# A change to a kernel

A Trainium2 kernel in raw Bass. Each change is traced through the code before it is run; then its result is given, and at the end why.

## The inputs

From the reference program:

~~~python
D_MODEL = 1024
BATCH = 1
SEQ = 512
DEPTH = 2
N_A = (DEPTH + 1) // 2
N_B = DEPTH - N_A
GLA_HEADS = 4
QK_DIM = D_MODEL // 2
V_DIM = D_MODEL
DK = QK_DIM // GLA_HEADS
DV = V_DIM // GLA_HEADS
GATE_RANK = 16
GATE_NORMALIZER = 16.0
CHUNK = 64
A_IN_DIM = 2 * QK_DIM + V_DIM + GATE_RANK + V_DIM
SB_HEADS = 16
SB_HEAD_DIM = D_MODEL // SB_HEADS
SB_DIM = SB_HEADS * SB_HEAD_DIM
Q_BLOCK = 128
N_GROUPS = 4
EXPERTS_PER_GROUP = 4
N_EXPERTS = N_GROUPS * EXPERTS_PER_GROUP
TOP_K = 2
D_EXPERT = D_MODEL // 2
RMS_EPS = 1e-6
kernel_name = "yoco_gla_stickbreaking_hmoe"
_drawn_inputs = setup_inputs
def setup_inputs(seed: int = 0) -> dict:
    key = jax.random.key(seed)
    ks = iter(jax.random.split(key, 32))
    f32 = jnp.float32
    def nrm(shape, scale):
        return jax.random.normal(next(ks), shape, f32) * scale
    def gain(shape):
        return 1.0 + 0.01 * jax.random.normal(next(ks), shape, f32)
    D = D_MODEL
    return {
        "x": jax.random.normal(next(ks), (BATCH, SEQ, D), f32),
        "a_norm": gain((N_A, D)),
        "a_w_in": nrm((N_A, D, A_IN_DIM), D ** -0.5),
        "a_w_gk2": nrm((N_A, GATE_RANK, QK_DIM), GATE_RANK ** -0.5),
        "a_b_gk2": nrm((N_A, QK_DIM), 0.01),
        "a_o_norm": gain((N_A, DV)),
        "a_w_out": nrm((N_A, V_DIM, D), V_DIM ** -0.5),
        "kv_norm": gain((D,)),
        "w_kv": nrm((D, 2 * SB_DIM), D ** -0.5),
        "b_norm": gain((N_B, D)),
        "b_w_q": nrm((N_B, D, SB_DIM), D ** -0.5),
        "b_w_out": nrm((N_B, SB_DIM, D), SB_DIM ** -0.5),
        "m_norm": gain((DEPTH, D)),
        "m_w_group": nrm((DEPTH, D, N_GROUPS), D ** -0.5),
        "m_b_group": nrm((DEPTH, N_GROUPS), 0.01),
        "m_w_expert": nrm((DEPTH, D, N_EXPERTS), D ** -0.5),
        "m_b_expert": nrm((DEPTH, N_EXPERTS), 0.01),
        "m_w_gate": nrm((DEPTH, N_EXPERTS, D, D_EXPERT), D ** -0.5),
        "m_w_up": nrm((DEPTH, N_EXPERTS, D, D_EXPERT), D ** -0.5),
        "m_w_down": nrm((DEPTH, N_EXPERTS, D_EXPERT, D), D_EXPERT ** -0.5),
        "final_norm": gain((D,)),
    }
def setup_inputs(seed=0):
    import zlib
    import numpy as np
    out = dict(_drawn_inputs(seed))
    spreads = {}
    factors = {'a_b_gk2': 3.748,
     'kv_norm': 4.57,
     'b_norm': 7.94,
     'm_b_group': 2.79,
     'm_b_expert': 3.998,
     'final_norm': 5.898}
    for name, (base, spread) in spreads.items():
        noise = np.random.default_rng([zlib.crc32(name.encode()), seed]).standard_normal(out[name].shape)
        drawn = base * np.exp(spread * noise) if base else spread * noise
        out[name] = __import__('jax').numpy.asarray(drawn.astype(out[name].dtype))
    for name, factor in factors.items():
        out[name] = (out[name] * factor).astype(out[name].dtype)
    return out
~~~

## The kernel

This version passes the check below. Parts that the changes do not touch are left out, as marked.

~~~python
from contextlib import ExitStack
import concourse.bass as bass
import numpy as np
from concourse import mybir
F32 = mybir.dt.float32
F32R = mybir.dt.float32r
BF16 = mybir.dt.bfloat16
I32 = mybir.dt.int32
U32 = mybir.dt.uint32
ALU = mybir.AluOpType
ACT = mybir.ActivationFunctionType
AX = mybir.AxisListType
P = 128
D = 1024
T = 512
NT = T // P
KT = D // P
EPS = 1e-6
LAYERS = 2
GH, DK, DV, RANK, CHUNK = 4, 128, 256, 16, 64
# ... lines 21 to 25 left out
SH, SD = 16, 64
# ... lines 27 to 30 left out
ZC = 5 * T // 2
NG, EG = 4, 4
NE = NG * EG
F = 512
NR = NG + NE
CAP = 96
MAX_OVER = 10
HALF, REST = 64, CAP - 64
# ... lines 39 to 45 left out
BK = 4
BN = 512
# ... lines 48 to 58 left out
        for ins in instructions:
# ... lines 60 to 62 left out
def trunk(nc, x, a_norm, a_w_in, a_w_gk2, a_b_gk2, a_o_norm, a_w_out, kv_norm, w_kv, b_norm, b_w_q,
          b_w_out, m_norm, m_w_group, m_b_group, m_w_expert, m_b_expert, m_w_gate, m_w_up, m_w_down,
          final_norm, out):
    with ExitStack() as ctx:
# ... lines 67 to 70 left out
        rows = nc.dram_tensor("normed_rows", [T, D], F32).ap()
# ... lines 72 to 77 left out
        with nc.sbuf_tensor("xT_f", [P, 4, BW], F32) as xT_f:
# ... lines 79 to 82 left out
        with nc.sbuf_tensor("w_f", [P, 4, BW], F32) as w_f:
# ... lines 84 to 86 left out
        with nc.sbuf_tensor("s_f", [P, 2 * ZC], F32) as s_f:
# ... lines 88 to 96 left out
        pad = sb("pad", [P, 14336 + DV])
        zeros = sb("zeros", [P, 256])
        ident = sb("ident", [P, P])
        ident_b = sb("ident_b", [P, P], BF16)
        neg_mask = sb("neg_mask", [P, P], BF16)
        before = sb("before", [P, P], BF16)
# ... lines 103 to 123 left out
        def region(start, width):
            return pad[:, start:start + width]
        raw_slots = [raw[:, s, :] for s in range(RAW)]
        hi_slots, lo_slots = ([w[:, s, :] for s in range(SPLIT)] for w in (w_hi, w_lo))
        pair_slots = [t[:, 2 * n:2 * n + 2, :] for t in (raw, w_f, xT_f) for n in range(2)]
        pair_slots.append(xn[:, :, :].rearrange("p (b i) n -> p b (i n)", b=2))
        for layer in range(LAYERS):
            hi_slots.append(pad_r[:, 4096 * layer:4096 * layer + BW])
            lo_slots.append(pad_r[:, 4096 * layer + BW:4096 * layer + 2 * BW])
        qT = region(0, 2048).rearrange("p (h t) -> p h t", h=GH)
        kT = region(2048, 2048).rearrange("p (h t) -> p h t", h=GH)
        kinv = region(4096, 2048).rearrange("p (h t) -> p h t", h=GH)
        gate = region(6144, 2048).rearrange("p (h t) -> p h t", h=GH)
        lrT = pad[0:RANK, 4096:4096 + T]
        wgk2 = pad[0:RANK, 4096 + T:4096 + 2 * T]
        v = region(8192, 4096).rearrange("p (i n) -> p i n", i=NT)
        states = [region(n, 1024).rearrange("p (h e) -> p h e", h=GH) for n in (12288, 13312, 2048, 3072)]
        reset = region(12288, T)
        onorm = region(14336, DV)
        sg = raw[:, 2:4, :].rearrange("p s n -> p (s n)").rearrange("p (i n) -> p i n", i=NT)
        cum = xn[:, 0:2, :].rearrange("p a (b t) -> p (a b) t", b=2)
        kT1 = region(0, 4096).rearrange("p (q t) -> p q t", q=KT)
        qT1 = region(4096, 4096).rearrange("p (q t) -> p q t", q=KT)
        rawf = raw[:, 0:2, :].rearrange("p s n -> p (s n)")
        wt = rawf[:, 0:5 * T]
        zt = [rawf[:, 5 * T:7 * T], rawf[:, 7 * T:8 * T], gain[:, :]]
        L_hi = [pad_r[:, 12288:12288 + 4 * T], s_hi[:, 0:T], xn_r[:, 4 * T:6 * T]]
        L_lo = [xn_r[:, 0:4 * T], s_lo[:, 0:T], xn_r[:, 6 * T:8 * T]]
        xq = region(0, XG * 3 * P * 2).rearrange("p (b n) -> p b n", b=XG)
        xg = pad[0:CAP, 3072:3072 + D]
        sil2, hid2, y2 = region(4096, 3 * P), region(4608, 3 * P), region(5120, 6 * P)
        xe = [s_f[:, ZC * n:ZC * n + KT * CAP].rearrange("p (k c) -> p k c", k=KT) for n in range(2)]
# ... lines 156 to 164 stand in the diff
        xg_hi, xg_lo = (t[:, 0:KT * CAP].rearrange("p (k c) -> p k c", k=KT) for t in (s_hi, s_lo))
        lr_hi, lr_lo = (t[:, 0:KT * RANK].rearrange("p (k c) -> p k c", k=KT) for t in (s_hi, s_lo))
        diag = region(13312 + P, NT * P).rearrange("p (i t) -> p i t", i=NT)
        gain_rows = pad[0:5 * KT, 13312:13312 + P]
        free = [6144]
        def scratch(*shape):
            n = int(np.prod(shape))
            free[0] += n
            t = region(free[0] - n, n)
# ... lines 174 to 176 left out
        lg = region(13312, NT * NR).rearrange("p (i e) -> p i e", i=NT)
        beats = region(13312 + NT * NR, 4 * NT * NR)
# ... lines 179 to 190 left out
        at_row, at_tile = scratch(2 * NT, CAP), scratch(2 * NT, MAX_OVER)
# ... lines 192 to 207 left out
        ps = ctx.enter_context(nc.psum_tensor("ps", [P, 8, 512], F32))
        psf = ps[:, :, :].rearrange("p b n -> p (b n)")
# ... lines 210 to 217 left out
        V = sems("lo_done first_lo dve_chain gains_out qk_out lr_ready ms_ready diag_ready xn_ready xT_lo_done h_half gates_in "
                 "gate_abs gate_cum q_dec k_inv gate_toend k_toend att_out state_done og_ready r_ready hT_half "
                 "group_diff second_diff sel_ready places_ready tokens_ready quads_ready pos_ready last_list combined rstd_ready z_abs L_done L_lo_done oT_lo_done")
        M = sems("gains_tr bc_done blk_used xT_tr lr_done gates_done ktok_tr att_done upd_done inter_done out_half hT_tr logits_done "
# ... lines 222 to 226 left out
        E = expert_sems("first", "x_loaded1 x_loaded2 x_loaded3 x_in h_in")
# ... lines 228 to 237 left out
        ve, se, te, ge = nc.vector, nc.scalar, nc.tensor, nc.gpsimd
# ... lines 239 to 249 left out
        def slot_of(p):
            return p if p <= OWN else (p - 1) % PAIR_SLOTS
        def pair_loads(i):
            return 32 * sum(slot_of(p) == i for p in range(NE * E_BLOCKS // 2))
        def pair_of(layer, p, g=0):
            i = slot_of(p)
            before = pair_loads(i) * layer + (DENSE_LOADS * (layer + 1) if i < 2 or i == OWN else 0)
            n = 0 if p <= OWN else (p - 1) // PAIR_SLOTS
            return raw_loaded[i], before + 32 * (STEPS * E_BLOCKS // 2 // PAIR_SLOTS * g + n + 1)
# ... lines 259 to 302 left out
        def z_of(q, part):
            first = (0, 1024, 2560)[2 * q % 3] if part == 0 else 2048 if part == 1 else (0, 1024, 2560)[(2 * q + 1) % 3]
            return psf[:, first:first + (T if part == 1 else 2 * T)]
        def block_of(part, r, i):
            first = {0: T * r, 1: T * r, 2: 2 * P * r, 3: T * r + 3 * P}[i]
            return slice(first, first + ZW[i])
        PART_OF = [2, 0, 1, 0]
# ... lines 310 to 318 left out
        def last_banks(layer, i):
            first = D * i if layer else D * min(i, 1)
            return psf[:, first:first + D]
        XT = [0, NT, None, 2 * NT]
        def tile_banks(turn, i):
            first = D * (i % 2) + (0 if turn == 1 else 2048)
# ... lines 325 to 341 left out
        def _(sp):
            def load(src, c):
# ... lines 344 to 346 left out
                elif layer:
                    sp.wait_ge(M["blk_used"], L_BLOCKS - 10 + 2 * (n // 2 + 1))
                sp.dma_start(raw_slots[raw_slot(c)].rearrange("p (k n) -> p k n", n=src.shape[2]), src).then_inc(raw_of(c)[0], 16)
            def load_pair(layer, p, blocks, g=0):
                B = blocks_of(layer)
                if p == OWN:
                    sp.wait_ge(A["rows_stored"], 16 * NT * (layer + 1))
                elif p > OWN:
                    sp.wait_ge(M["blk_used"], number(B + 2 * (p - PAIR_SLOTS - (p == OWN + 1)) + 2, g))
                elif p < 2:
                    sp.wait_ge(V["lo_done"], splits(B - 3 + 2 * p))
                else:
                    sp.wait_ge(M["blk_used"], B - 2 if p < 4 else B)
                for n, src in enumerate(blocks):
                    sp.dma_start(pair_slots[slot_of(p)][:, n, :].rearrange("p (k n) -> p k n", n=src.shape[2]),
                                 src).then_inc(pair_of(layer, p)[0], 16)
# ... lines 363 to 376 left out
            for layer in range(LAYERS):
# ... lines 378 to 383 left out
                B = blocks_of(layer)
# ... lines 385 to 408 left out
        def _(act):
            def split(c):
                act.wait_ge(*raw_of(c))
                if used_before_split(c):
                    act.wait_ge(M["blk_used"], used_before_split(c))
                hi, raw_block = hi_slots[split_slot(c)], raw_slots[raw_slot(c)]
                if gain_of(c) is None:
                    se.copy(hi, raw_block).then_inc(A["hi_done"], 1)
# ... lines 417 to 437 left out
            def rsqrt_first(first, last):
                norms[0] += 1
                act.wait_ge(V["ms_ready"], norms[0])
                se.activation(y1[:, first:last], ms[:, first:last], ACT.Ln).then_inc(A["act_chain"], 1)
                act.wait_ge(A["act_chain"], norms[0])
                se.activation(y0[:, first:last], y1[:, first:last], ACT.Exp, scale=-0.5).then_inc(A["rs_first"], 1)
            def out_tiles(layer):
                def squares(j, first, last, n):
                    act.wait_ge(V["h_half"], h_halves(layer, j, last // BN - 1))
                    se.activation(xn[:, j, first:last], h[:, j, first:last], ACT.Square,
                                  accum_out=ss[:, n:n + 1]).then_inc(A["half_squared"], 1)
                def hT_out(j, width):
# ... lines 450 to 452 left out
                    se.copy(hT[j % 2][:, 0:width], psf[:, 0:width]).then_inc(A["hT_out"], 1)
                def rows_out(j):
                    act.dma_start(rows[j * P:(j + 1) * P, :], xn[:, j, :]).then_inc(A["rows_stored"], 16)
# ... lines 456 to 483 left out
            def tile_hi(turn, i):
                act.wait_ge(M["xT_tr"], XT[turn] + i + 1)
                se.copy(tile_of(xT_hi, i), tile_banks(turn, i).rearrange("p (k t) -> p k t", k=KT)).then_inc(A["xT_hi_done"], 1)
# ... lines 487 to 489 left out
            def panel_out_tokens(p, last_block, dst, func=ACT.Copy):
                act.wait_ge(M["blk_used"], last_block + 1)
# ... lines 492 to 501 left out
            se.copy(lr_hi, lr_raw[:, :, :]).then_inc(A["lr_hi_done"], 1)
# ... lines 503 to 534 left out
            se.copy(gate[:, 0:2, :], ps[:, 0:2, :]).then_inc(A["ktok_out"], 1)
# ... lines 536 to 568 left out
            def silu(S, i, reuse=True):
                if reuse:
                    act.wait_ge(S["mul"], i)
                se.activation(sil, ps[0:CAP, 0, :], ACT.Silu).then_inc(S["silu"], 1)
            def h_hi(S, i, out):
                act.wait_ge(S["h_tr"], i + 1)
                se.copy(out, ps[:, 6, 0:BK * CAP].rearrange("p (k c) -> p k c", k=BK)).then_inc(S["h_hi"], 1)
            def silu_of_parts(i, used, g=0, reuse=True):
                act.wait_ge(M["blk_used"], number(used, g))
                if reuse:
                    act.wait_ge(E["mul"], i)
                se.activation(sil2[:, 0:2 * P], ps[:, 0, 0:2 * P], ACT.Silu)
                se.activation(sil2[:, 2 * P:3 * P], ps[:, 1, 0:P], ACT.Silu).then_inc(E["silu"], 1)
            def y_out_of_parts(i, used, g=0, stored=None):
                act.wait_ge(M["blk_used"], number(used, g))
                if stored is not None:
                    act.wait_ge(E["y_stored"], 16 * Y_STORES * stored)
                se.copy(y2, psf[:, 1024:1024 + D - 2 * P]).then_inc(E["y_out"], 1)
            def y_out(S, i):
                se.copy(y_sb, psf[0:CAP, 1024:2048]).then_inc(S["y_out"], 1)
            def experts(layer):
                B, I = blocks_of(layer), NE * layer
# ... lines 591 to 597 left out
                with act.Fori(0, LOOPS) as g:
                    for k in range(2, 2 + STEPS):
                        step(STEPS * g + (I + 1 + k), B + 4 + E_BLOCKS * k, g)
                step(I + NE - 1, B + LAST, 0)
                S, W = O[layer], OW[layer]
                def tile(j):
# ... lines 604 to 606 left out
                    for b, (kind, half) in enumerate((k, f) for k in "gud" for f in (0, 1)):
                        if b:
                            act.wait_ge(W["lo"], 6 * j + b)
                        src = expert_block(layer, kind, e, half)
# ... lines 611 to 615 left out
                        se.copy(hi_slots[b % SPLIT], over_raw).then_inc(W["hi"], 1)
                        if b == 3:
                            silu(S, j, False)
                            h_hi(S, j, ht_over[0])
                    act.wait_ge(W["used"], 6 * j + 6)
                    y_out(S, j)
                over_loop(act, layer, tile)
                if layer + 1 < LAYERS:
                    split((layer + 1) * L_BLOCKS)
# ... lines 625 to 631 stand in the diff
            se.preload_act_table_set(LN_EXP)
            split(B + 2)
            for i in range(NT):
                tile_hi(3, i)
                squares_of(2, i)
            rsqrt_first(0, NT)
            rstd_row_out(2)
            split(B + 3)
            panel_out_tokens(8, B + 1, v[:, :, 0:BN])
            split(B + 4)
            split(B + 5)
            panel_out_tokens(9, B + 3, v[:, :, BN:2 * BN])
# ... lines 644 to 651 left out
            def weights(q, part):
                if part == 1 and q:
                    act.wait_ge(M["av_done"], q)
                act.wait_ge(M["sums_done"], 3 * q + (2, 1, 3)[part])
                se.activation(wt[:, ZPARTS[part]], z_of(q, part), ACT.Exp).then_inc(A["weights_done"], 1)
            def oT_hi(q):
                act.wait_ge(M["av_done"], q + 1)
                se.copy(xT_hi[:, q, :], ps[:, 7, :]).then_inc(A["oT_hi_done"], 1)
# ... lines 660 to 688 left out
        def _(dve):
# ... lines 690 to 719 left out
            def mean_square(event, first, last):
                dve.wait_ge(A["ssq_done"], NT * (event // 2) + last)
                ve.tensor_scalar(ms[:, first:last], ss[:, first:last], 1.0 / D, EPS, ALU.mult, ALU.add).then_inc(V["ms_ready"], 1)
# ... lines 723 to 725 left out
            def diagonals():
                for i in range(NT):
                    ve.tensor_scalar(diag[:, i, :], ident[:, :], rstd[:, i:i + 1], None, ALU.mult).then_inc(V["diag_ready"], 1)
# ... lines 729 to 737 left out
            def panel_out_features(p, last_block, dst, scale=1.0):
                dve.wait_ge(M["blk_used"], last_block + 1)
# ... lines 740 to 748 left out
            def out_tiles(layer):
                B, squared = blocks_of(layer), (NT + 1) * layer
                ve.memset(beats, 0.0)
                def add(j, half):
                    if j < NT - 1:
                        dve.wait_ge(M["out_half"], out_halves(layer, j, half))
                    else:
                        dve.wait_ge(M["blk_used"], B - 2 + 2 * half)
# ... lines 757 to 765 left out
                for j in range(NT - 1):
# ... lines 767 to 769 left out
                    ve.tensor_scalar(ms[:, j:j + 1], ss[:, j:j + 1], 1.0 / D, EPS, ALU.mult, ALU.add).then_inc(V["ms_ready"], 1)
# ... lines 771 to 782 left out
                ve.tensor_copy(hT[j % 2][:, BN:D], ps[:, 1, :]).then_inc(V["hT_half"], 1)
# ... lines 784 to 904 left out
            def mul(S, i, reuse=True):
# ... lines 906 to 908 left out
                ve.tensor_tensor(hid, sil, ps[0:CAP, 1, :], ALU.mult).then_inc(S["mul"], 1)
            def x_first(layer):
                for f in (0, 1):
                    dve.wait_ge(E["x_tr"], 2 * layer + (f + 1))
                    ins = ve.tensor_copy(xe[0][:, 4 * f:4 * f + 4, :],
                                         ps[:, 4 + f, 0:4 * CAP].rearrange("p (k c) -> p k c", k=4))
                ins.then_inc(E["x_in"], 1)
            def x_in(layer, s, turn, n):
                dve.wait_ge(E[f"x_loaded{s}"], x_loads(layer, s, turn))
                ve.transpose(xe[n].rearrange("p k (g t) -> p g k t", g=GROUPS),
                             xq[:, s, :].rearrange("p (g d k) -> p g k d", g=GROUPS, k=KT)).then_inc(E["x_in"], 1)
            def mul_of_parts(i):
                dve.wait_ge(E["silu"], i + 1)
                if not isinstance(i, int) or i > 0:
                    dve.wait_ge(E["h_in"], i)
                ve.tensor_tensor(hid2[:, 0:2 * P], sil2[:, 0:2 * P], ps[:, 0, 2 * P:4 * P], ALU.mult)
                ve.tensor_tensor(hid2[:, 2 * P:3 * P], sil2[:, 2 * P:3 * P], ps[:, 1, P:2 * P], ALU.mult).then_inc(E["mul"], 1)
            def h_in(i, n):
                dve.wait_ge(E["mul"], i + 1)
                for q in range(4):
                    for t in range(2):
                        at = 2 * (q // 2) + t
                        ve.transpose(he[n][QUAD * q:QUAD * (q + 1), :, QUAD * t:QUAD * (t + 1)],
                                     hid2[QUAD * at:QUAD * (at + 1), P * (q % 2):P * (q % 2 + 1)].rearrange("p (d k) -> p k d", k=BK))
                ve.transpose(he[n][:, :, HALF:CAP], hid2[:, 2 * P:3 * P].rearrange("p (d k) -> p k d", k=BK)).then_inc(E["h_in"], 1)
# ... lines 934 to 937 left out
            def experts(layer):
                B, I = blocks_of(layer), NE * layer
# ... lines 940 to 942 left out
                def step(i, s, turn, n, between=lambda: None, behind=lambda: None):
                    if s is not None:
                        x_in(layer, s, turn, 1 - n)
                    mul_of_parts(i)
                    between()
                    h_in(i, n)
# ... lines 949 to 955 stand in the diff
                with dve.Fori(0, LOOPS) as g:
                    for k in range(2, 2 + STEPS):
                        s, ahead = (k + 2) % XG, (k + 2) // XG
                        step(STEPS * g + (I + 1 + k), s, g + (ahead - (s == 0)), (k + 1) % 2)
                step(I + NE - 1, None, 0, 1)
                S, W = O[layer], OW[layer]
                def tile(j):
                    dve.wait_ge(S["turn"], j + 1)
                    x_lo(S, j)
                    for b in range(6):
# ... lines 966 to 968 left out
                        if b == 3:
                            dve.wait_ge(W["used"], 6 * j + 4)
                            mul(S, j, False)
# ... lines 972 to 976 left out
            tt, ts, red, stt = ve.tensor_tensor, ve.tensor_scalar, ve.tensor_reduce, ve.scalar_tensor_tensor
            def over4(a, n):
                return a.unsqueeze(2).broadcast_to([P, NT, n])
            def ids(c, of, width):
                return tt(ids_b[:, :, c, 0:width], of, token_id[:, c, :].unsqueeze(2).broadcast_to([P, 2 * NT, width]), ALU.mult)
            def tokens_in(bank, first, width):
                link(ve.tensor_copy(token_f[:, 0:width], ps[0:CAP, bank, width:2 * width]))
                tt(token[:, first:first + width], ps[0:CAP, bank, 0:width], token_f[:, 0:width], ALU.add).then_inc(V["tokens_ready"], 1)
            def row_quarter_numbers(layer):
                tt(list_f, ps[0:CAP, 4, 0:NE], token_f[:, 0:NE], ALU.add).then_inc(V["tokens_ready"], 1)
# ... lines 987 to 989 left out
            def router(layer):
                fours = lg.rearrange("p i (q a) -> p (i q) a", a=NG)
                pairs = beats.rearrange("p (q n) -> p q n", n=NG * NG)
# ... lines 993 to 1016 left out
                tt(row_b[:, :, :], index[:, :].unsqueeze(1).broadcast_to([P, 2 * NT, CAP]),
                   rank_k.unsqueeze(2).broadcast_to([P, 2 * NT, CAP]), ALU.is_equal).then_inc(V["places_ready"], 1)
# ... lines 1019 to 1022 left out
                tt(gd, lg[:, :, 0:NG], over4(gm, NG), ALU.subtract).then_inc(V["group_diff"], 1)
                link(red(m12.rearrange("p k i -> p (k i)"), mm, AX.X, ALU.add))
                tt(dd, m12[:, 1, :], m12[:, 0, :], ALU.subtract).then_inc(V["second_diff"], 1)
                dve.wait_ge(M["lists_done"], 3 * layer + 1)
                tokens_in(4, 0, NE)
            def overflow_places(layer):
# ... lines 1029 to 1044 left out
                link(tt(base_k, base_k, o_k, ALU.add))
                link(stt(base_k, base_k, float(NE - 1), e_k, ALU.add, ALU.subtract))
                link(tt(base_k, base_k, step_k, ALU.mult))
                link(tt(tile_k, base_k, e_k, ALU.add))
                link(tt(at_tile, index[:, NE:TILES].unsqueeze(1).broadcast_to([P, 2 * NT, MAX_OVER]),
                        tile_k.unsqueeze(2).broadcast_to([P, 2 * NT, MAX_OVER]), ALU.is_equal),
                     stt(p_k, tile_k, float(CAP), row_k, ALU.mult, ALU.add),
                     tt(over_cmp, ovend.unsqueeze(1).broadcast_to([P, MAX_OVER, NE]),
                        index[:, 0:MAX_OVER].unsqueeze(2).broadcast_to([P, MAX_OVER, NE]), ALU.is_le))
# ... lines 1054 to 1063 left out
            def token_weights(layer):
                dve.wait_ge(A["router_exp"], 2 * layer + 2)
                link(red(gs, gd, AX.X, ALU.add),
                     ts(denom, ex, 1.0, None, ALU.add))
                link(ve.reciprocal(gw, gs),
                     ve.reciprocal(rs, denom))
                link(tt(w12[:, 0, :], rs, gw, ALU.mult))
# ... lines 1071 to 1077 stand in the diff
                        dve.wait_ge(E[f"x_loaded{i}"], outputs_loaded(layer, i))
                    else:
                        dve.wait_ge(V["combined"], added(layer, i, k - 1))
                    if k < 2:
                        ins = ve.scalar_tensor_tensor(h[:, i, :], y_rows[COMBINE.index((i, k))], w12[:, k, i:i + 1], h[:, i, :],
                                                      ALU.mult, ALU.add)
                    else:
                        dve.wait_ge(M["last_done"], NT * layer + i + 1)
                        ins = ve.tensor_tensor(h[:, i, :], h[:, i, :], last_banks(layer, i), ALU.add)
# ... lines 1087 to 1090 left out
            B = L_BLOCKS
# ... lines 1092 to 1176 left out
        def _(pe):
# ... lines 1178 to 1194 left out
            def dense_first(p, c, turn, event, first, between, between_half, behind=lambda i: None):
                def half(j, n):
# ... lines 1197 to 1209 left out
                    if j == NT - 1:
                        ins.then_inc(M["blk_used"], 1)
# ... lines 1212 to 1224 left out
            def dense(p, c, feature_major):
                for n in (0, 1):
# ... lines 1227 to 1240 left out
                    ins.then_inc(M["blk_used"], 1)
            def gains_transposed():
                pe.wait_ge(A["gains_loaded"], 16 * 5)
                te.transpose(ps[:, 7, 0:5 * KT], gain_rows, ident[0:5 * KT, 0:5 * KT]).then_inc(M["gains_tr"], 1)
# ... lines 1245 to 1338 left out
            def out_proj(layer):
                c = L_BLOCKS * layer + 12
                def half(j, n, between=lambda: None):
                    if j >= 2:
                        pe.wait_ge(V["h_half"], h_halves(layer, j - 2, n))
                    for b in (0, 1):
# ... lines 1345 to 1356 left out
                        if j == NT - 1:
                            ins.then_inc(M["blk_used"], 1)
# ... lines 1359 to 1362 left out
                def h_transposed_to(j, ks):
                    pe.wait_ge(V["h_half"], h_halves(layer, j, ks[-1] // BK))
# ... lines 1365 to 1417 left out
            def x_transposed(S, i, loads):
                pe.wait_ge(S["x_loaded0"], loads)
                for f in (0, 1):
                    for k in range(4):
                        ins = te.transpose(ps[:, 4 + f, CAP * k:CAP * (k + 1)],
                                           xg[:, every(KT, 4 * f + k)], ident[0:CAP, 0:CAP])
                    ins.then_inc(S["x_tr"], 1)
            def up_block(which, half, slot, used):
                for kk in range(BK):
                    k = BK * half + kk
                    wide = slice(BN * kk, BN * (kk + 1))
# ... lines 1429 to 1431 left out
            def down_block(half, slot, used, a_hi, a_lo):
                for kk in range(2):
                    k = 2 * half + kk
                    for n in range(2):
                        wide = slice(D * kk + BN * n, D * kk + BN * (n + 1))
# ... lines 1437 to 1439 left out
            def h_transposed(S, i):
                pe.wait_ge(S["mul"], i + 1)
                for k in range(BK):
                    ins = te.transpose(ps[:, 6, CAP * k:CAP * (k + 1)], hid[:, every(BK, k)], ident[0:CAP, 0:CAP])
                ins.then_inc(S["h_tr"], 1)
            def lists(n_lists, bank, width):
                pe.wait_ge(V["places_ready"], n_lists)
                for n in range(2 * NT):
                    ins = te.matmul(ps[0:CAP, bank, 0:2 * width], row_b[:, n, :], ids_b[:, n, :, 0:width],
                                    start=n == 0, stop=n == 2 * NT - 1)
# ... lines 1450 to 1477 stand in the diff
                        pe.wait_ge(E["y_out"], i)
                    pe.wait_ge(*pair_of(layer, p, g))
                    w = pair_slots[slot_of(p)]
                    def h_block(k, kind):
                        return he[m][:, k, HALF * kind:HALF + REST * kind]
# ... lines 1483 to 1499 stand in the diff
                    for n in range(4):
                        ins = te.matmul(ps[QUAD * n:QUAD * (n + 1), 6, NE * group:NE * (group + 1)],
                                        ident[0:CAP, QUAD * group:QUAD * (group + 1)], list_f[:, :],
                                        start=group == 0, stop=True, skip_group_check=True)
                ins.then_inc(M["lists_done"], 1)
                x_transposed(E, layer, x_loads(layer, 0, -1))
                up(I, 0, 0, 0, layer > 0)
                lists(2 * layer + 2, 7, MAX_OVER)
# ... lines 1508 to 1514 stand in the diff
                    up(i, p, (k + 1) % 2, g)
                    down(i - 1, p + 2, k % 2, g)
                for k in range(2):
                    step(0, k)
                last_transposed()
# ... lines 1520 to 1522 left out
                i, p = I + NE - 1, 2 + E_BLOCKS // 2 * (NE - 2)
                up(i, p, 1)
                down(i - 1, p + 2, 0)
                S, W = O[layer], OW[layer]
                def tile(j):
                    pe.wait_ge(E["y_out"], NE * (layer + 1) - 1)
                    pe.wait_ge(E["h_in"], NE * (layer + 1))
# ... lines 1530 to 1532 left out
                    for b in range(6):
                        pe.wait_ge(W["lo"], 6 * j + (b + 1))
                        if b == 4:
                            pe.wait_ge(S["h_lo"], j + 1)
                        if b < 4:
                            up_block(b // 2, b % 2, b % SPLIT, W["used"])
                        else:
                            down_block(b - 4, b % SPLIT, W["used"], *ht_over)
                        if b == 3:
# ... lines 1542 to 1548 stand in the diff
                for i in tiles:
# ... lines 1550 to 1557 stand in the diff
                for i in range(NT):
                    o = ps[:, 5, NE * i:NE * (i + 1)]
                    for j in range(i):
                        te.matmul(o, ones_b[:, :], sel_b[:, j, :], start=j == 0, stop=False)
                    te.matmul(o, before[:, :], sel_b[:, i, :], start=i == 0, stop=True)
                o = ps[:, 5, NE * NT:NE * (NT + 1)]
                for j in range(NT):
                    ins = te.matmul(o, ones_b[:, :], sel_b[:, j, :], start=j == 0, stop=j == NT - 1)
# ... lines 1566 to 1570 left out
            B = L_BLOCKS
# ... lines 1572 to 1586 left out
            def score(q, r, i, first=0, last=T, start=True):
                rows, part = slice(SD * r, SD * (r + 1)), PART_OF[i]
                a = block_of(part, r, i).start
                return te.matmul(z_of(q, part)[:, a + first:a + min(last, ZW[i])], kT1[rows, q, P * i:P * (i + 1)],
                                 qT1[rows, q, P * i + first:min(P * i + last, T)], start=start, stop=True,
                                 skip_group_check=True)
            def mask(q, i, r):
                a = block_of(PART_OF[i], r, i).start
                return te.matmul(z_of(q, PART_OF[i])[:, a:a + P], ident_b[:, :], neg_mask[:, :], start=False, stop=True,
                                 skip_group_check=True)
# ... lines 1597 to 1669 left out
        def _(pool):
# ... lines 1671 to 1680 left out
            select(ident[:, :], ident[:, :], ALU.not_equal, 1.0, -1, 1).then_inc(G["consts"], 1)
# ... lines 1682 to 1716 left out
            ge.tensor_tensor(sg3, sg3, onorm.unsqueeze(1).broadcast_to([P, NT * GH, DV]), ALU.mult).then_inc(G["sg_ready"], 1)
            def experts(layer):
                I = NE * layer
# ... lines 1720 to 1722 left out
                def gather_quarters(i):
                    for group in range(GROUPS):
                        pool.indirect_dma_start(out=xq[:, i % XG, 2 * P * group:2 * P * (group + 1)], out_offset=None, in_=row_quarters,
                                                in_offset=bass.IndirectOffsetOnAxis(ap=quads[:, group, i:i + 1], axis=0)
                                                ).then_inc(E[f"x_loaded{i % XG}"], 16)
# ... lines 1728 to 1737 left out
                def store(S, row):
                    pool.dma_start(table[bass.ds(row, CAP), :], y_sb).then_inc(S["y_stored"], 16)
                def gather_next(i):
                    pool.wait_ge(E["x_in"], I + (i - XG + 1))
# ... lines 1742 to 1744 left out
                for i in range(1, NE):
                    if i + XG + 1 < NE:
                        gather_next(i + XG + 1)
                    pool.wait_ge(E["y_out"], I + i)
                    for n in range(2):
                        pool.dma_start(table[bass.ds((i - 1) * CAP, HALF), D // 2 * n:D // 2 * (n + 1)],
                                       y2[HALF * n:HALF * (n + 1), 0:D // 2]).then_inc(E["y_stored"], 16)
                    for n in range(4):
                        pool.dma_start(table[bass.ds((i - 1) * CAP + HALF, REST), D // 4 * n:D // 4 * (n + 1)],
                                       y2[REST * n:REST * (n + 1), D // 2:D - 2 * P]).then_inc(E["y_stored"], 16)
                pool.wait_ge(E["y_stored"], 16 * Y_STORES * (NE - 1) * (layer + 1))
                pool.wait_ge(E["x_in"], I + NE)
                pool.wait_ge(G["zeroed"], 16 * (MAX_OVER + 1))
                S = O[layer]
                def tile(j):
# ... lines 1760 to 1763 left out
                    pool.wait_ge(S["y_out"], j + 1)
# ... lines 1765 to 1771 left out
                for n, (i, k) in enumerate(COMBINE):
                    pool.indirect_dma_start(out=y_rows[n], out_offset=None, in_=table,
                                            in_offset=bass.IndirectOffsetOnAxis(ap=pos[:, k, i:i + 1], axis=0)).then_inc(E[f"x_loaded{i}"], 16)
# ... lines 1775 to 1810 left out
~~~

## The check

Each version is built for the chip and then run in the instruction-level simulator with its race detector on. The run must end, and the outputs must be finite and agree with the reference within bounds. A version can fail by a data race, a semaphore race, a deadlock, NaN or inf, wrong values, a read of memory that it has not written, or a refusal by the build. The simulator fills memory that was never written with NaN and refuses most reads of bytes that still belong to an earlier tile. The race detector takes semaphore waits and drains, with what follows from them, as order. Queue order serves between TensorE's matmuls and transposes, except in the row-tile case below; on another engine it does not order a compute instruction's write after an earlier compute instruction's read, whatever the distance. It also counts as data races, when nothing orders them, two engines on one PSUM bank and 32-partition quadrant, reads included; two matmuls from different row tiles of one tiling mode into one bank and quadrant; and two Pool instructions in which different Q7 cores both read or both write the same 16 partitions, the cores being counted from each operand's start partition. A wait on an engine's compute instruction covers its earlier compute instructions. Most reads of SBUF or PSUM bytes last written under another tensor's name are refused, padding included.

## Change 1, to the kernel above

~~~diff
--- before.py
+++ after.py
@@ -156,9 +156,11 @@
         he = [s_f[:, n:n + BK * CAP].rearrange("p (k c) -> p k c", k=BK) for n in (ZC + KT * CAP, KT * CAP)]
         sil = pad[0:CAP, 4096:4096 + F]
         hid = pad[0:CAP, 4608:4608 + F]
+        y_last = region(8192, D - 2 * P)
         y_sb = pad[0:CAP, 8192:8192 + D]
         over_raw = region(9728, BW)
-        last_rows = pad[0:CAP, 11776:11776 + T]
+        twice, fourfold = (region(n, NT * P).rearrange("p (i s) -> p i s", i=NT) for n in (9216, 9728))
+        rows_twice, rows_fourfold = region(11776, T), region(13312, T)
         ht_over = [pad_r[:, 12288 + n * BK * CAP:12288 + (n + 1) * BK * CAP].rearrange("p (k c) -> p k c", k=BK) for n in (0, 1)]
         y_rows = [xn[:, i, :] for i in range(NT)] + [region(D * i, D) for i in range(NT)]
         rstd_row = region(12800, T)
@@ -625,7 +627,7 @@
                     split((layer + 1) * L_BLOCKS + 1)
                 act.wait_ge(M["blk_used"], B + NE * E_BLOCKS)
                 act.wait_ge(G["over_ended"], layer + 1)
-                y_out(E, I + NE - 1)
+                se.copy(y_last, psf[:, 1024:1024 + D - 2 * P]).then_inc(E["y_out"], 1)
             out_tiles(0)
             experts(0)
             B = L_BLOCKS
@@ -949,7 +951,8 @@
                     behind()
                 def last_list_out():
                     dve.wait_ge(M["last_tr"], layer + 1)
-                    ve.tensor_copy(last_rows, ps[0:CAP, 7, :]).then_inc(V["last_list"], 1)
+                    ve.tensor_copy(rows_twice, ps[:, 7, :])
+                    ve.tensor_copy(rows_fourfold, ps[:, 6, :]).then_inc(V["last_list"], 1)
                 step(I, 1, 0, 0, lambda: token_places(layer))
                 step(I + 1, 2, 0, 1, behind=lambda: token_weights(layer))
                 step(I + 2, 3, 0, 0, behind=last_list_out)
@@ -1071,7 +1074,10 @@
                 link(tt(w12[:, 1, :], w12[:, 0, :], ex, ALU.mult))
                 link(stt(base_k, tile_k, float(NE - 1), w12[:, :, :].rearrange("p k i -> p (k i)"), ALU.is_equal, ALU.mult))
                 link(tt(at_row, row_b[:, :, :], base_k.unsqueeze(2).broadcast_to([P, 2 * NT, CAP]), ALU.mult))
-                tt(at_row[:, 0:NT, :], at_row[:, 0:NT, :], at_row[:, NT:2 * NT, :], ALU.add).then_inc(V["last_list"], 1)
+                for t, first, width in ((twice, 0, HALF), (fourfold, HALF, REST)):
+                    a, b = (at_row[:, n:n + NT, first:first + width].unsqueeze(2).broadcast_to([P, NT, P // width, width]) for n in (0, NT))
+                    ins = tt(t.rearrange("p i (n s) -> p i n s", s=width), a, b, ALU.add)
+                ins.then_inc(V["last_list"], 1)
             def combine(layer, i, terms=range(3)):
                 for k in terms:
                     if k == 0:
@@ -1450,28 +1456,32 @@
                 ins.then_inc(M["lists_done"], 1)
             def experts(layer):
                 B, I = blocks_of(layer), NE * layer
-                def column_tiles(bank, ks, last_k, stationary, weights, width):
-                    for kind, parts in enumerate((2, 4)):
-                        rows = P // parts
-                        for k in ks:
-                            for n in range(parts):
-                                ins = te.matmul(ps[rows * n:rows * (n + 1), bank + kind, 0:width // parts],
-                                                stationary(k, kind), weights(k, parts, n),
-                                                start=k == 0, stop=k == last_k, skip_group_check=True)
-                    ins.then_inc(M["blk_used"], 2)
-                def up(i, p, m, g=0, reuse=True, pairs=range(2)):
+                def column_tiles(kind, bank, ks, last_k, stationary, weights, width):
+                    parts = (2, 4)[kind]
+                    rows = P // parts
+                    for k in ks:
+                        for n in range(parts):
+                            ins = te.matmul(ps[rows * n:rows * (n + 1), bank + kind, 0:width // parts],
+                                            stationary(k, kind), weights(k, parts, n),
+                                            start=k == 0, stop=k == last_k, skip_group_check=True)
+                    return ins
+                def up(i, p, m, g=0, reuse=True):
                     pe.wait_ge(E["x_in"], i + 1)
-                    for n in pairs:
-                        if n == 0 and reuse:
-                            pe.wait_ge(E["mul"], i)
-                        pe.wait_ge(*pair_of(layer, p + n, g))
-                        w = pair_slots[slot_of(p + n)]
-                        def x_block(k, kind):
-                            return xe[m][:, k, HALF * kind:HALF + REST * kind]
-                        def w_block(k, parts, part):
-                            first = BN * (k % BK)
-                            return w[:, :, first + BN // parts * part:first + BN // parts * (part + 1)]
-                        column_tiles(0, range(BK * n, BK * (n + 1)), KT - 1, x_block, w_block, 2 * F)
+                    if reuse:
+                        pe.wait_ge(E["mul"], i)
+                    for kind in (0, 1):
+                        for n in (0, 1):
+                            if kind == 0:
+                                pe.wait_ge(*pair_of(layer, p + n, g))
+                            w = pair_slots[slot_of(p + n)]
+                            def x_block(k, kind):
+                                return xe[m][:, k, HALF * kind:HALF + REST * kind]
+                            def w_block(k, parts, part):
+                                first = BN * (k % BK)
+                                return w[:, :, first + BN // parts * part:first + BN // parts * (part + 1)]
+                            ins = column_tiles(kind, 0, range(BK * n, BK * (n + 1)), KT - 1, x_block, w_block, 2 * F)
+                            if kind == 1:
+                                ins.then_inc(M["blk_used"], 2)
                 def down(i, p, m, g=0):
                     pe.wait_ge(E["h_in"], i + 1)
                     if not isinstance(i, int) or i > 0:
@@ -1483,17 +1493,8 @@
                     def w_block(k, parts, part):
                         first = D * (k % 2) + D // parts * part
                         return w[:, k // 2, first:first + D // parts]
-                    column_tiles(2, range(BK), BK - 1, h_block, w_block, D)
-                def down_by_token(i, p):
-                    pe.wait_ge(E["h_in"], i + 1)
-                    pe.wait_ge(E["y_out"], i)
-                    pe.wait_ge(*pair_of(layer, p))
-                    w = pair_slots[slot_of(p)]
-                    for k in range(BK):
-                        for n in range(2):
-                            first = D * (k % 2) + BN * n
-                            ins = te.matmul(ps[0:CAP, 2 + n, :], he[1][:, k, :], w[:, k // 2, first:first + BN],
-                                            start=k == 0, stop=k == BK - 1)
+                    for kind in (1, 0):
+                        ins = column_tiles(kind, 2, range(BK), BK - 1, h_block, w_block, D)
                     ins.then_inc(M["blk_used"], 2)
                 pe.wait_ge(V["tokens_ready"], 3 * layer + 2)
                 for group in range(GROUPS):
@@ -1508,7 +1509,8 @@
                 def last_transposed():
                     pe.wait_ge(V["last_list"], 2 * layer + 1)
                     for t in range(NT):
-                        ins = te.transpose(ps[0:CAP, 7, P * t:P * (t + 1)], at_row[:, t, :], ident[:, :])
+                        te.transpose(ps[:, 7, P * t:P * (t + 1)], twice[:, t, :], ident[:, :])
+                        ins = te.transpose(ps[:, 6, P * t:P * (t + 1)], fourfold[:, t, :], ident[:, :])
                     ins.then_inc(M["last_tr"], 1)
                 def step(g, k):
                     i, p = STEPS * g + (I + 1 + k), 2 + E_BLOCKS // 2 * k
@@ -1542,7 +1544,7 @@
                             h_transposed(S, j)
                     pe.wait_ge(S["y_out"], j + 1)
                 over_loop(pe, layer, tile)
-                down_by_token(i, p + 3)
+                down(i, p + 3, 1)
             def last_to_tokens(layer, tiles):
                 pe.wait_ge(V["last_list"], 2 * layer + 2)
                 pe.wait_ge(E["y_out"], NE * (layer + 1))
@@ -1550,8 +1552,12 @@
                     if layer == 0 and i >= 2:
                         pe.wait_ge(V["combined"], added(layer, i - 1, 2))
                     for n in range(2):
-                        ins = te.matmul(last_banks(layer, i)[:, BN * n:BN * (n + 1)], last_rows[:, P * i:P * (i + 1)],
-                                        y_sb[:, BN * n:BN * (n + 1)], start=True, stop=True)
+                        te.matmul(last_banks(layer, i)[:, BN * n:BN * (n + 1)], rows_twice[HALF * n:HALF * (n + 1), P * i:P * (i + 1)],
+                                  y_last[HALF * n:HALF * (n + 1), 0:BN], start=True, stop=False, skip_group_check=True)
+                    for n in range(4):
+                        ins = te.matmul(last_banks(layer, i)[:, 2 * P * n:2 * P * (n + 1)],
+                                        rows_fourfold[REST * n:REST * (n + 1), P * i:P * (i + 1)],
+                                        y_last[REST * n:REST * (n + 1), BN:BN + 2 * P], start=False, stop=True, skip_group_check=True)
                     ins.then_inc(M["last_done"], 1)
             def router(layer):
                 pe.wait_ge(V["sel_ready"], layer + 1)
~~~

### Trace

1. The hunks in order.
- Regions: adds `y_last` (pad 8192..8960, 128 partitions), `twice` (9216..9728), `fourfold` (9728..10240), `rows_twice` (11776..12288) and `rows_fourfold` (13312..13824). Drops `last_rows`.
- ACT: the final copy of each layer goes to `y_last` from psf 1024..1792, with the same `E["y_out"]` increment.
- DVE `last_list_out`: two copies, from banks 7 and 6.
- DVE `token_weights`: two adds spread the list to 2×64 and 4×32 columns.
- PE `column_tiles` takes one `kind`; `up` runs kind 0 over both pairs, then kind 1. `down` runs kinds 1, 0. `down_by_token` goes.
- PE `last_transposed`: eight transposes into banks 7 and 6.
- PE: the last expert uses `down(i, p + 3, 1)`.
- PE `last_to_tokens`: two K=64 matmuls and four K=32 matmuls per token tile.

2. Regions. Does `rows_fourfold` land on live data? It covers `lg` (13312..13392), `beats` (13392..13712) and part of `diag` (13440..13952). It is written in `last_list_out`, behind `dve.wait_ge(M["last_tr"], layer + 1)`. PE reaches that increment only after `pe.wait_ge(V["last_list"], 2 * layer + 1)`, which is incremented at the end of `token_weights`. A wait on a DVE instruction covers its earlier ones, so the router's DVE accesses are ordered before. `ht_over` ends at 12288 + 2·384 = 13056 and misses it. `rows_twice` starts at 11776, exactly where `over_raw` (9728 + 2048) ends. `twice` ends where `over_raw` starts. `fourfold` is overlapped by `over_raw`, whose load is in lines left out. The scratch list is also partly left out.

3. ACT copy. Its source is bank 2 in full and bank 3 columns 0..255, on 128 partitions. With `down`, kind 0 writes bank 2 on partitions 0..63 and 64..127, 512 columns each. Kind 1 writes bank 3 on four 32-partition tiles, 256 columns each. All of the source is therefore written. The copy waits for `B + NE * E_BLOCKS`, and the last increment of 2 in `down` comes after both kinds. `y_last` overlaps `y_sb`; `act.wait_ge(G["over_ended"], layer + 1)` stands before the overwrite.

4. `token_weights`. For `twice`, `at_row[:, n:n + 4, 0:64]` is broadcast to [128, 4, 2, 64] and the output view is [128, 4, 2, 64]. For `fourfold`, the slice 64..96 goes to [128, 4, 4, 32]. The sizes agree, and the preceding product is inside `link`. The increment sits on the second add, which covers the first.

5. `up`. Does moving both increments to kind 1 release a pair too early or starve a waiter? For each p there are still two increments of 2. Pair n is used by kind 0 and then kind 1, and the increment for n is on its last kind 1 matmul. A pair is free only then, as the count says. Both `pair_of` waits occur in kind 0, before any kind 1 use. Bank 0 starts at k=0 and stops at k=7, and so does bank 1, each on its own quadrants. ACT's silu waits for the total after n=1, so bank 0 is finished too. PE's later kind 0 work needs no increment of pair 0 that itself waits on pair 1, since the two slots are different.

6. `down` for the last expert. i = I + 15, so it waits for `E["h_in"]` ≥ i+1, and for the earlier `y_out` as the dropped function did. The pair is p+3 and the buffer is `he[1]`, as before. One increment of 2 replaces one increment of 2. The stationary columns are 0..63 for kind 0 and 64..95 for kind 1. Different column tiles use disjoint quadrants, so these share a bank legally.

7. `last_transposed`. Is bank 6 free? The quarter-list matmuls wrote it before `up(I, ...)`. A DVE reader of them would be covered by the `last_list` wait; its lines are left out. `te.transpose(ps[:, 6, ...], fourfold[:, t, :], ident)` has [128,128] operands. The increment is on the last transpose. DVE then reads both banks in full, and `h_transposed` in the overflow loop comes much later, behind `S["mul"]` from DVE.

8. `last_to_tokens`, numbers for layer 0, i = 0. `last_banks(0, 0)` is psf 0..1023, banks 0 and 1.
- K=64, n=0: rows 0..63, bank 0, start=True. n=1: rows 64..127, bank 1, start=True. These are different row tiles but different banks.
- K=32, n=0: rows 0..31, columns 0..255, bank 0. n=1: rows 32..63, columns 256..511, bank 0. n=2: rows 64..95, bank 1 columns 0..255. n=3: rows 96..127, bank 1 columns 256..511.

Values first: quarter n of the output comes from partitions 32n of `y_last` columns 512..767, which matches `down` kind 1. The first matmul covers the whole bank, so the accumulating ones add correctly.

9. Now the row tiles. Stationary `rows_fourfold[0:32]` and `rows_fourfold[32:64]` select array rows 0 and 32, in one tiling mode (32 rows by 128 columns). Both outputs cover all 128 partitions, thus all four quadrants, and both lie in bank 0. Is anything between them? The loop body is one `te.matmul`; there is no wait, and no full-array matmul intervenes. `ins.then_inc(M["last_done"], 1)` comes only after n=3. The columns are disjoint, but the Trainium skill's PSUM page says that different row tiles may not access one bank at the same time, that software must synchronise them, and that such writes of one tiling mode into one bank and quadrant raise the collision error; it names no exception for disjoint columns. Queue order does not serve across row tiles of one tiling mode in one bank and quadrant. The pair n=2, n=3 repeats this in bank 1.

10. Could the attention code's similar shape excuse it? `score` for block 2 puts r=0 and r=1 (64-row tiles) in one bank too. Its calls are in lines left out, so nothing there closes step 9.

11. Forecast. The risk that stands is in `last_to_tokens`: adjacent K=32 matmuls from array rows 0 and 32 into bank 0, every quadrant, unordered, on every schedule, for every token tile. It is met in layer 0, before the outputs can be compared. The arithmetic, the counts and the printed regions hold. The expected failure is a data race of the PSUM bank kind.

Verdict before the run: it fails with a data race (chance of passing: 10 in 100).

### Result

The version failed with a data race.

~~~text
PsumBankConflict: PSUM bank conflict (core 0): PE WRITE(ps) and the earlier PE WRITE(ps) both use PSUM bank 0, partitions 0-31, and nothing orders them: the earlier instruction is PE instruction #2246 and engine PE is only synchronized with PE instructions through #2243. PSUM collision: two Tensor Engine matmuls from different row tiles (stationary operands at SBUF partitions 0 and 32, tiling mode 32x128) write the same PSUM bank quadrant (partitions 0-127 and 0-127) without ordering. The PE array runs different row tiles of one tiling mode concurrently; on trn2 this is NRT error 1004 (PSUM_COLLISION) at 4 or more fp32 columns per matmul and silently wrong sums at 1-2 columns.
Prior Instruction I-4970 :  PE Matmult out=[dt.float32@ps_set:[[4096, 128], [1, 256]]] in=[dt.float32@pad_set+8704:[[14592, 32], [1, 256]], dt.float32@pad_set+13312:[[14592, 32], [1, 128]]] start_tensor_calc=False stop_tensor_calc=True tile_size=(32, 128) tile_position=(0, 0) 
Current Instruction I-4971 :  PE Matmult out=[dt.float32@ps_set+256:[[4096, 128], [1, 256]]] in=[dt.float32@pad_set+475648:[[14592, 32], [1, 256]], dt.float32@pad_set+480256:[[14592, 32], [1, 128]]] start_tensor_calc=False stop_tensor_calc=True tile_size=(32, 128) tile_position=(32, 0) 
~~~

## Trying a fix

Step 9 found this. #2246 (I-4970, row tile 0) and I-4971 (row tile 32) write bank 0 columns 0..255 and 256..511 in mode 32x128, unordered. Quarters 2 and 3 repeat it in bank 1. Each pair needs a completion wait on every token tile.

~~~diff
--- before.py
+++ after.py
@@ -951,5 +951,5 @@
                     behind()
                 def last_list_out():
-                    dve.wait_ge(M["last_tr"], layer + 1)
+                    dve.wait_ge(M["last_tr"], (NT + 1) * layer + 1)
                     ve.tensor_copy(rows_twice, ps[:, 7, :])
                     ve.tensor_copy(rows_fourfold, ps[:, 6, :]).then_inc(V["last_list"], 1)
@@ -1555,5 +1555,8 @@
                         te.matmul(last_banks(layer, i)[:, BN * n:BN * (n + 1)], rows_twice[HALF * n:HALF * (n + 1), P * i:P * (i + 1)],
                                   y_last[HALF * n:HALF * (n + 1), 0:BN], start=True, stop=False, skip_group_check=True)
-                    for n in range(4):
+                    for n in (0, 2, 1, 3):
+                        if n == 1:
+                            ins.then_inc(M["last_tr"], 1)
+                            pe.wait_ge(M["last_tr"], (NT + 1) * layer + i + 2)
                         ins = te.matmul(last_banks(layer, i)[:, 2 * P * n:2 * P * (n + 1)],
                                         rows_fourfold[REST * n:REST * (n + 1), P * i:P * (i + 1)],
~~~

Quarters 0 and 2 use separate banks and complete before 1 and 3, also in separate banks. last_tr then rises five times per layer: once for the transposes, four times for token tiles, so DVE waits for 1 and 6 and PE for 2..5 and 7..10. The added increments follow DVE's copy through last_list. A left-out wait on last_tr would break the count, and a hidden fault around over_raw could appear. A pass remains likelier. Chance of passing: 82 in 100.

The patched version passed the check.

The run confirms that the wait on `last_tr` removes the conflict in both layers and that its counts fit; the patched version was not run on a chip. The patch cures the fault and keeps the whole change. It gives up the overlap of quarters 0 and 2 with 1 and 3 in each token tile. That no left-out line waits on `last_tr`, and that the left-out calls of `last_to_tokens` take the tiles 0 to 3 once each and in order, were guesses at unprinted code, which the passing run supports.

## Why change 1 failed

The deciding rule is that different row tiles of one tiling mode must not write one bank and quadrant unordered, even in disjoint columns. The check's text and the Trainium skill's PSUM page both give it. Before the change, `last_rows` and `y_sb` started at partition 0 with depth 96, so there was one row tile, and each n had its own bank.

A chip would be harmed too. The skill page gives error 1004 at 4 or more fp32 columns per matmul, and here there are 256. The failing version on a chip: not run.

The trace in hindsight. The forecast was right and by the true cause. Step 9 decided it, and step 8 gave the columns and banks on which it rests; both hold. Step 11 is wrong in one detail: it puts the pair into bank 0 for every token tile, but `last_banks` gives bank 0 only to tile 0 of each layer, and the other tiles meet the same conflict in later banks.

Step 2 left open whether the load of `over_raw` is ordered against `fourfold`. Step 7 left the DVE reader of bank 6 to lines left out. The patched version keeps the spread lists and both transposed banks, and it passed, so the check found no fault at either place. The printed text does not show how many overflow tiles these inputs bring, so the pass alone does not prove the order against `over_raw`. The patched version also keeps the new order of kinds in `up` and `down`, which supports steps 5 and 6. Step 10 left the `score` calls open, and they are still not printed.

To carry over. When a contraction is cut into pieces that start at different SBUF partitions, list for each matmul its row tile and its output bank. Those of one tiling mode from different row tiles need different banks or quadrants, or something that orders them, such as a completion wait, even if their columns are disjoint.
